# A change to a kernel

A Trainium2 kernel in raw Bass. Each change is traced through the code before it is run; then its result is given, and at the end why.

## The inputs

From the reference program:

~~~python
D_MODEL = 2048
BATCH = 1
SEQ = 256
DEPTH = 2
N_MIXERS = 4
HEAD_DIM = 128
N_HEADS = D_MODEL // HEAD_DIM
N_KV_HEADS = 4
GROUP = N_HEADS // N_KV_HEADS
INNER = N_HEADS * HEAD_DIM
KV_WIDTH = N_KV_HEADS * HEAD_DIM
IDX_HEADS = 16
IDX_DIM = 64
DSA_TOPK = 256
MOBA_BLOCK = 256
MOBA_TOPK = 3
RET_HEADS = 8
RET_QK_DIM = D_MODEL // RET_HEADS
RET_V_DIM = 2 * RET_QK_DIM
RET_INNER = RET_HEADS * RET_V_DIM
RET_CHUNK = 128
Q_BLOCK = 128
ROPE_THETA = 10000.0
EPS = 1e-6
NEG = -1e30
A_WIDTHS = (INNER, KV_WIDTH, KV_WIDTH, INNER, IDX_HEADS * IDX_DIM, IDX_DIM, IDX_HEADS)
B_WIDTHS = (INNER, KV_WIDTH, KV_WIDTH, INNER)
C_WIDTHS = (RET_HEADS * RET_QK_DIM, RET_HEADS * RET_QK_DIM, RET_INNER, RET_INNER)
D_WIDTHS = (INNER, INNER, INNER, INNER, N_HEADS)
DEPTH_2 = 1
N_MEM = 256
MIX_W = D_MODEL // 2
GLA_HEADS = 4
GLA_DV = MIX_W // GLA_HEADS
GLA_DK = GLA_DV // 2
GLA_RANK = 16
GLA_TAU = 16.0
GLA_CHUNK = 64
SB_HEADS = 8
SB_DH = MIX_W // SB_HEADS
SB_BLOCK = 128
def setup_inputs(seed=0):
    out = dict(first_inputs(seed))
    for name, value in second_inputs(seed + 1).items():
        if name != "x":
            out[name + "_2"] = value
    return out
def setup_inputs(seed=0):
    import zlib
    import numpy as np
    out = dict(_drawn_inputs(seed))
    spreads = {}
    factors = {'a_q_norm': 8.0,
     'a_k_norm': 8.0,
     'b_norm': 8.0,
     'b_q_norm': 8.0,
     'b_k_norm': 8.0,
     'attn_norm_2': 9.866,
     'gla_b_a_2': 4.2,
     'gla_out_norm_2': 64.0,
     'sb_q_norm_2': 200.0,
     'sb_k_norm_2': 200.0,
     'mem_norm_2': 108.352,
     'mem_q_norm_2': 26.526,
     'mem_k_norm_2': 94.482,
     'ffn_norm_2': 32.421}
    for name, (base, spread) in spreads.items():
        noise = np.random.default_rng([zlib.crc32(name.encode()), seed]).standard_normal(out[name].shape)
        drawn = base * np.exp(spread * noise) if base else spread * noise
        out[name] = __import__('jax').numpy.asarray(drawn.astype(out[name].dtype))
    for name, factor in factors.items():
        out[name] = (out[name] * factor).astype(out[name].dtype)
    return out
~~~

## The kernel

This version passes the check below. Parts that the changes do not touch are left out, as marked.

~~~python
from contextlib import ExitStack
import numpy as np
import concourse.bass as bass
from concourse import mybir
F32 = mybir.dt.float32
F32R = mybir.dt.float32r
I32 = mybir.dt.int32
ALU = mybir.AluOpType
ACT = mybir.ActivationFunctionType
AX = mybir.AxisListType
P = 128
T = 256
TT = T // P
D = 2048
KT = D // P
NB = 512
KC = 4
RAW = 2
SPL = 4
LEAD = 3
HD = 128
# ... lines 22 to 26 left out
SCALE = float(HD) ** -0.5
N_KEEP = T // 4
IDX_HEADS, IDX_DIM = 16, 64
W0 = P + T
RSQRT_SEED = 1597463007.0
A_COLS = dict(q=0, k=2048, v=2560, gate=3072, qi=5120, ki=6144)
F_FF = 5632
FF_PARTS = ((0, 4), (4, 4), (8, 3))
GLA_HEADS, GLA_DK, GLA_DV, GLA_CHUNK, GLA_TAU = 4, 128, 256, 64, 16.0
SB_HEADS, MEM_HEADS, MEM_DH = 8, 4, 256
# ... lines 37 to 43 stand in the diff
        self.k, self.reg = k, None
    def __call__(self, d=0):
        v = self.k + d
        return v if self.reg is None else self.reg + v
    def step(self, n=1):
        self.k += n
# ... lines 50 to 86 left out
def program(nc, io, out):
    ctx = ExitStack()
    with ctx:
        base = (nc.sbuf_base + 63) // 64 * 64
        top = [base]
        def at(name, shape, offset, dt=F32):
            return nc.alloc_sbuf_tensor_at(name, shape, dt, offset=offset)
        def sb(name, shape, dt=F32):
# ... lines 95 to 101 left out
        def sem(name):
            return ctx.enter_context(nc.semaphore(name))
        N_GAINS = 5 * KT + 6
        MEM_Q, MEM_K, SB_Q, SB_K = 5 * KT, 5 * KT + 2, 5 * KT + 4, 5 * KT + 5
# ... lines 106 to 115 left out
        ident_t = sb("ident", [P, P])
        ident = ident_t[:]
        ends = sb("ends", [P, 2])
        gains = sb("gains", [P, N_GAINS])
# ... lines 120 to 127 left out
        rope_q = sb("rope_q", [P, 2, TT, HD])
# ... lines 129 to 136 left out
        K = 1024
        kT = area("kT", [P, GROUPS, T], 0)
        v_nat = area("v_nat", [P, TT, GROUPS * HD], 4 * K)
        proj = area("proj", [P, TT, NB], 8 * K)
        rot = area("rot", [P, TT, NB], 12 * K)
# ... lines 142 to 149 left out
        qiT = at("qiT", [P, IDX_HEADS // 2, T], a1_at)
        kiT = at("kiT", [P, T], a1_at + 8 * K)
        ki2 = at("ki2", [P, TT, P], a1_at + 9 * K)
        rope64 = at("rope64", [P, 2, TT, IDX_DIM], a1_at + 10 * K)
# ... lines 154 to 157 left out
        def area2(name, shape, offset, dt=F32):
            n = 4
            for s in shape[1:]:
                n *= s
            assert arena2 + offset + n <= nc.sbuf_usable_end, (name, arena2 + offset + n, nc.sbuf_usable_end)
            return at(name, shape, arena2 + offset, dt)
        a1_hi_end, a1_lo_end = a1_at + 8 * K, a1_at + 24 * K
        sq = area2("squares", [P, 7, P], 42 * K + 512)
        cum64, after64, after, ones, strict, at_most, at_least = (sq[:, n, :] for n in range(7))
        mem_nat = area2("mem_nat", [P, TT, D], 24 * K + 512)
        mkT = area2("mkT", [P, KT // 2, T], 0)
        mv = area2("mv", [P, TT, 1024], 8 * K)
        mqT = area2("mqT", [P, KT // 2, T], 16 * K)
        pre = area2("pre", [P, TT, NB], 24 * K)
        pre_t = area2("pre_t", [P, TT, NB], 28 * K)
        m_probs = area2("m_probs", [P, 2, TT, T], 32 * K)
        m_probsT = area2("m_probsT", [P, 2, TT, T], 36 * K)
        stat = area2("stat", [P, 4, 8], 40 * K)
        mem_ss = area2("mem_ss", [P, TT], 41 * K)
        mem_rstd = area2("mem_rstd", [P, TT], 41 * K + 32)
        gq = area2("gq", [P, TT, NB], 24 * K)
        gk = area2("gk", [P, TT, NB], 28 * K)
        gv = at("gv", [P, TT, 1024], a1_hi_end)
        gr = at("gr", [P, TT, 1024], a1_lo_end)
# ... lines 182 to 208 left out
        pre_q = at("pre_q", [P, TT, NB], base_x)
# ... lines 210 to 216 left out
        x_mid = nc.dram_tensor("x_mid", (P, TT, D), F32, kind="Internal").ap()
        x_new = area("x_new", [P, 2, TT, NB], 0)
        row_sq2 = at("row_sq2", [P, TT, D], a1_at)
# ... lines 220 to 226 stand in the diff
            return range(2 * p, 2 * p + 2)
        def chunk_loads(c, d):
            n = 16 * ((c.k + d) // RAW + 1)
# ... lines 230 to 232 left out
        G = [[bank(f"gemm{b}_{t}") for t in range(TT)] for b in range(2)]
        M = [bank("turn0"), bank("turn1")]
        L = bank("logits")
        O = bank("mixed")
        raw_in = [sem(f"raw_in{s}") for s in range(RAW)]
        hi_done, lo_done, chunk_done = sem("hi_done"), sem("lo_done"), sem("chunk_done")
        block_read = sem("block_read")
        m_full, m_hi, m_free = sem("m_full"), sem("m_hi"), sem("m_free")
# ... lines 241 to 246 stand in the diff
        rot_ready = sem("rot_ready")
        max_ready, probs_ready = sem("max_ready"), sem("probs_ready")
        gate_ready, silu_ready = sem("gate_ready"), sem("silu_ready")
        relu_ready = sem("relu_ready")
        xn_kept = sem("xn_kept")
        squares_ready = sem("squares_ready")
        gains_free = sem("gains_free")
        out_done = sem("out_done")
        for_act, from_act = sem("for_act"), sem("from_act")
        for_pe = sem("for_pe")
        sig_ready = sem("sig_ready")
        mem_in, small_in, x_kept, x_back = sem("mem_in"), sem("small_in"), sem("x_kept"), sem("x_back")
        x_final = sem("x_final")
        phase_done = sem("phase_done")
# ... lines 261 to 266 left out
        wA, wAo, wB, wBo = (chunks_of(io[n][0]) for n in ("a_w_in", "a_w_out", "b_w_in", "b_w_out"))
# ... lines 268 to 273 left out
        def _(sp):
            c = Count()
            def load(view, kc, col, width=NB):
# ... lines 277 to 279 left out
                sp.dma_start(raw[:, s, :, 0:width], view[:, kc, :, bass.ds(col, width)]).then_inc(raw_in[s], 16)
                c.step()
            def load_block(view, col, width=NB):
                for kc in range(KT // KC):
                    load(view, kc, col, width)
# ... lines 285 to 293 stand in the diff
                if w is wB:
                    load_block(w, cols["k"])
                    load_block(w, cols["v"])
                for j in loop(sp, 0, GROUPS, {c: 8}):
                    load_block(w, cols["q"] + j * NB)
                    load_block(w, cols["gate"] + j * NB)
                for b, kc in ORDER_12:
                    load(w_out, kc, b * NB)
            for b in range(2):
                load_block(w_in, IN_COLS["mq"] + b * NB)
            for b in range(4):
                load_block(w_kv, b * NB)
# ... lines 306 to 346 left out
        def _(pool):
# ... lines 348 to 353 left out
            ):
                pool.dma_start(dst, src).then_inc(const_in, 16)
# ... lines 356 to 358 left out
            pool.dma_start(qk_gain[:, 0, :], io["b_q_norm"][0].partition_broadcast(P)).then_inc(table_in, 16)
            pool.dma_start(qk_gain[:, 1, :], io["b_k_norm"][0].partition_broadcast(P)).then_inc(table_in, 16)
# ... lines 361 to 363 left out
            pool.dma_start(sq[:], io["c_squares"][:, 1:, :]).then_inc(small_in, 16)
            for t in range(TT):
                pool.dma_start(mem_nat[:, t, :], io["mem"][0, t * P:(t + 1) * P, :]).then_inc(mem_in, 16)
            pool.wait_ge(phase_done, 2)
            pool.dma_start(w_a2[:], io["w_a2"][0]).then_inc(small_in, 16)
            pool.dma_start(b_a[:], io["b_a"][0].partition_broadcast(P)).then_inc(small_in, 16)
            pool.dma_start(g_gain[:], io["gla_norm"][0].partition_broadcast(P)).then_inc(small_in, 16)
# ... lines 371 to 373 left out
        def _(act):
            c, m, mh = Count(), Count(), Count()
            nb, s_max, s_gate = Count(), Count(), Count()
            def split_hi(d=0):
                k = c.k + d
                n = chunk_width(c, d)
                act.wait_ge(raw_in[k % RAW], chunk_loads(c, d))
                if k >= SPL:
                    act.wait_ge(chunk_done, c(d + 1 - SPL))
                act.activation(w_hi[:, k % SPL, :, 0:n], raw[:, k % RAW, :, 0:n], ACT.Copy).then_inc(hi_done, 1)
            def ahead():
                if c.reg is not None or c.k + LEAD < N_CHUNKS:
                    split_hi(LEAD)
                c.step()
            def turned_hi(buf, k0, gain=None):
                act.wait_ge(m_full, m(1))
                src = M[m.k % 2][:].rearrange("p (k t) -> p k t", k=2)
# ... lines 391 to 399 left out
            def exps():
# ... lines 401 to 405 left out
                                          bias=row[:, 1, 2 * (h % HPG) + t:2 * (h % HPG) + t + 1], scale=SCALE,
                                          accum_out=row[:, 2, 2 * (h % HPG) + t:2 * (h % HPG) + t + 1])
                last.then_inc(probs_ready, 1)
# ... lines 409 to 416 stand in the diff
                (gain_rows[64:80, :], io["ffn_norm_2"][0].rearrange("(k p) -> k p", p=P)),
                (gain_rows[MEM_Q:MEM_Q + 2, :], io["mem_q_norm"][0].rearrange("(k p) -> k p", p=P)),
                (gain_rows[MEM_K:MEM_K + 2, :], io["mem_k_norm"][0].rearrange("(k p) -> k p", p=P)),
# ... lines 420 to 432 stand in the diff
            last.then_inc(squares_ready, 1)
            def relu_heads(p):
                for h in score_heads(p):
                    act.wait_ge(m_full, m(1))
                    act.activation(relus[:, h % 2, :], M[m.k % 2][:, 0:W0], ACT.Relu).then_inc(relu_ready, 1)
# ... lines 438 to 449 stand in the diff
                act.activation(silu_g[:], silu_g[:], ACT.Silu).then_inc(silu_ready, 1)
                s_gate.step()
            def turn(with_heads, with_blocks, b0, scoring=False):
                for p in range(8):
                    if with_blocks:
                        ahead()
                    if with_heads and p < 4:
                        exps()
                    if with_heads and 1 <= p <= 4:
                        skip_turned()
# ... lines 460 to 467 stand in the diff
                        nb.step(2)
            def tail_heads(b0):
                for p in range(4):
                    exps()
                    if p:
                        skip_turned()
                    yield
                skip_turned()
# ... lines 476 to 621 left out
            def sb_steps():
                def soft_part(pair, h):
                    act.wait_ge(l_full, 4 * GROUPS * 2 + MEM_HEADS + 3 * TT + 2 * pair + h + 1)
                    seq(act.activation(soft_p[:, h, :], L[:, 0:W0], ACT.Abs))
                    seq(act.activation(soft_p[:, h, :], soft_p[:, h, :], ACT.Exp, scale=-1.0))
                    answered(act.activation(soft_p[:, h, :], soft_p[:, h, :], ACT.Ln, bias=1.0))
                def weights(h):
                    asked()
                    answered(act.activation(stick[:, h, :], stick[:, h, :], ACT.Exp))
                for pair in range(SB_HEADS // 2):
                    yield
                    yield
                    soft_part(pair, 0)
                    yield
                    yield
                    soft_part(pair, 1)
                    weights(0)
                    yield
                    yield
                    weights(1)
                    yield
                    yield
                    skip_turned(2)
                    turned_hi(1, 8 + 2 * pair)
            steps = mem_steps()
            for b in range(7):
                blocks(1, steps=steps)
            for _ in steps:
                pass
# ... lines 651 to 656 stand in the diff
                if b == 2:
                    steps = late_start()
                blocks(1, steps=steps)
            branch_beside(steps)
            def merged_steps():
                for b in range(4):
                    for _ in range(8 if b == 0 else 6 if b == 1 else 0):
# ... lines 664 to 700 left out
        def _(v):
# ... lines 702 to 707 left out
            def split_lo(d=0):
                k = c.k + d
                v.wait_ge(hi_done, c(d + 1))
                n = chunk_width(c, d)
                v.tensor_tensor(w_lo[:, k % SPL, :, 0:n], raw[:, k % RAW, :, 0:n],
                                w_hi[:, k % SPL, :, 0:n].bitcast(F32), ALU.subtract).then_inc(lo_done, 1)
            def ahead():
                if c.reg is not None or c.k + LEAD < N_CHUNKS:
                    split_lo(LEAD)
                c.step()
            def read_block(dst, width=NB, rows=rstd):
                v.wait_ge(chunk_done, c())
                for t in range(TT):
                    last = v.tensor_scalar(dst[:, t, 0:width], G[nb.k % 2][t][:, 0:width], rows[:, t:t + 1], None,
                                           ALU.mult)
                    if t == TT - 1:
                        last.then_inc(block_read, 1)
                    nb.step(t)
                v.wait_ge(block_read, nb())
            def turned_lo(buf, k0, gain=None):
                v.wait_ge(m_full, m(1))
                v.wait_ge(m_hi, mh(1))
                src = M[m.k % 2][:].rearrange("p (k t) -> p k t", k=2)
# ... lines 731 to 739 left out
                last.then_inc(m_free, 1)
                m.step()
                mh.step()
            def turned_copy(dst):
                v.wait_ge(m_full, m(1))
                v.tensor_copy(dst, M[m.k % 2][:, 0:dst.free_size()]).then_inc(m_free, 1)
                m.step()
# ... lines 747 to 759 left out
            def norm_heads(buf, hd, n, tmp=None, then=None):
                tmp = rope_t[:] if tmp is None else tmp
                seq(v.tensor_tensor(tmp, buf, buf, ALU.mult))
                ms = newton[:, 3, 0:n]
                ms3 = ms.rearrange("p (t h) -> p t h", t=TT)
                seq(v.tensor_reduce(ms3, heads_of(tmp, hd), AX.X, ALU.add))
                rsqrt(ms, ms, hd, n)
                by = ms3[:, :, :, None].to_broadcast([P, TT, n // TT, hd])
                last = v.tensor_tensor(heads_of(buf, hd), heads_of(buf, hd), by, ALU.mult)
                seq(last) if then is None else last.then_inc(then, 1)
            def rotate(dst, src, table, hd):
                n, h = src.shape[2] // hd, hd // 2
                s4, d4 = heads_of(src, hd), heads_of(dst, hd)
                t4 = heads_of(rope_t[:, :, 0:src.shape[2]], hd)
                cos, sin = (table[:, i, :, None, :].to_broadcast([P, TT, n, hd]) for i in range(2))
                v.tensor_tensor(t4, s4, cos, ALU.mult)
                v.tensor_tensor(d4[:, :, :, 0:h], s4[:, :, :, h:hd], sin[:, :, :, 0:h], ALU.mult)
                seq(v.tensor_tensor(d4[:, :, :, h:hd], s4[:, :, :, 0:h], sin[:, :, :, h:hd], ALU.mult))
                v.tensor_tensor(dst, dst, rope_t[:, :, 0:src.shape[2]], ALU.add).then_inc(rot_ready, 1)
                s_rot.step()
# ... lines 780 to 813 left out
            def score(p):
                for h in score_heads(p):
                    v.wait_ge(relu_ready, s_relu(1))
                    s_relu.step()
                    prev = cmask if h == 0 else score_sum
                    for t in range(TT):
                        cols = slice(t * P, t * P + P * (t + 1))
                        last = v.scalar_tensor_tensor(out=score_sum[:, cols], in0=relus[:, h % 2, cols],
                                                      scalar=wi[:, t, h:h + 1], in1=prev[:, cols],
                                                      op0=ALU.mult, op1=ALU.add)
                    last.then_inc(m_free, 1)
                    m.step()
                    v.wait_ge(m_free, m())
            def keep_largest(t):
                cols = slice(t * P, t * P + P * (t + 1))
                for _ in range(N_KEEP // 8):
                    seq(v.max(top8[:], score_sum[:, cols]))
                    seq(v.match_replace(score_sum[:, cols], top8[:], score_sum[:, cols], TAKEN))
                seq(v.tensor_scalar(score_sum[:, cols], score_sum[:, cols], TAKEN / 2, NEG, ALU.is_gt, ALU.mult))
                seq(v.tensor_tensor(sel_mask[:, cols], score_sum[:, cols], cmask[:, cols], ALU.add))
# ... lines 834 to 836 left out
            def turn(with_heads, with_blocks, b0, scoring=False):
                for p in range(8):
                    if with_blocks and p == 4:
# ... lines 840 to 851 stand in the diff
                        if 1 <= p <= 4:
# ... lines 853 to 858 stand in the diff
                        turned_lo(1, b0)
                        turned_lo(1, b0 + 2)
                    if with_blocks and p == 7:
                        for i in range(2):
                            turned_copy(qT[:, 2 * i:2 * i + 2, :].rearrange("p h t -> p (h t)"))
                        read_gate()
            def read_query():
                v.wait_ge(chunk_done, c())
                for t in range(TT):
                    last = v.tensor_scalar(proj[:, t, :], G[nb.k % 2][t][:], rstd[:, t:t + 1], None, ALU.mult)
# ... lines 869 to 896 left out
            def project_out(gain, steps, then=None, back=False):
                for p in range(16):
# ... lines 899 to 916 left out
                    for b in range(3):
                        if p == TURN_AT[b] + 1:
                            turn_sum(b, gain)
            def last_sum(gain):
                yield
                yield
                turn_sum(3, gain)
# ... lines 924 to 934 stand in the diff
            v.wait_ge(squares_ready, 1)
# ... lines 936 to 969 stand in the diff
                    next(steps, None)
                read_block(proj)
                norm_heads(proj[:], HD, TT * HPG)
                rotate(rot[:], proj[:], rope_k, HD)
                for _ in range(4):
                    ahead()
                    next(steps, None)
                for _ in steps:
                    pass
                read_block(v_nat)
                for i in range(2):
                    turned_copy(kT[:, 2 * i:2 * i + 2, :].rearrange("p h t -> p (h t)"))
            def buffers_free():
                v.tensor_copy(newton[:, 3, 14:15], ident[:, 0:1]).then_inc(phase_done, 1)
# ... lines 984 to 999 left out
            def block_of(dst, width=NB, rows=rstd, steps=iter(())):
                for _ in range(4):
                    ahead()
                    next(steps, None)
                read_block(dst, width, rows)
            def turned_scaled(dst, cols):
                v.wait_ge(m_full, m(1))
                src = M[m.k % 2][:].rearrange("p (k t) -> p k t", k=2)
                for i in range(2):
                    last = v.tensor_scalar(dst[:, i, :], src[:, i, :], cols[i], None, ALU.mult)
                last.then_inc(m_free, 1)
                m.step()
            def gain_cols(first):
                return [gains[:, first + i:first + i + 1] for i in range(2)]
            def memory_steps():
                yield from last_sum(2)
# ... lines 1016 to 1021 stand in the diff
            for _ in range(4):
                ahead()
                next(steps, None)
            v.wait_ge(x_kept, 16)
            read_block(pre_q[:])
            for _ in range(4):
                ahead()
# ... lines 1029 to 1054 stand in the diff
                    yield
                    v.wait_ge(l_full, l(1))
                    l.step()
                    seq(v.tensor_reduce(stat[:, 0, 0:2], L[:].rearrange("p (t m) -> p t m", t=TT), AX.X, ALU.max))
                    ask(v.tensor_scalar(stat[:, 1, 0:2], stat[:, 0, 0:2], -MEM_DH ** -0.5, None, ALU.mult))
# ... lines 1060 to 1077 left out
            def merge(at_col, first, final=False):
# ... lines 1079 to 1086 left out
                if not first:
                    v.wait_ge(block_read, nb())
                    last = v.tensor_tensor(x[:, :, at_col], x[:, :, at_col], b_tmp[:], ALU.add)
                    last.then_inc(for_pe, 1) if final else seq(last)
# ... lines 1091 to 1101 left out
            def gla_steps():
                ask(v.tensor_copy(stat2[:], ga[:, 0, 0:1]))
                yield
                v.wait_ge(m_full, m(1))
                v.tensor_copy(gaT[:], M[m.k % 2][0:16, 0:T]).then_inc(m_free, 1)
                m.step()
                v.wait_ge(small_in, 64)
                for t in range(TT):
# ... lines 1110 to 1118 left out
                    v.scalar_tensor_tensor(out=log_a[:], in0=log_a[:], scalar=0.0, in1=e_in[:], op0=ALU.min,
                                           op1=ALU.subtract).then_inc(for_pe, 1)
                    yield
                    yield
                    v.wait_ge(m_full, m(1))
                    ask(v.tensor_copy(decay[:, t].rearrange("p h e -> p (h e)"), M[m.k % 2][:, 0:2 * GLA_HEADS]))
                    answer()
                    v.tensor_scalar(decay2[:], stat2[:], 1.0, None, ALU.mult).then_inc(m_free, 1)
# ... lines 1127 to 1134 left out
                    v.tensor_tensor(gk[:, t, :], gk[:, t, :], e_neg[:], ALU.mult).then_inc(for_pe, 1)
# ... lines 1136 to 1140 left out
                    v.wait_ge(m_full, m(1))
                    s4 = sT[:].rearrange("p (h t) -> p h t", h=GLA_HEADS)
                    bound = [b[:, None, :].to_broadcast([P, GLA_HEADS, P]) for b in (at_most, at_least)]
                    v.tensor_tensor(s4, M[m.k % 2][:].rearrange("p (h t) -> p h t", h=GLA_HEADS), bound[0],
                                    ALU.min).then_inc(m_free, 1)
                    m.step()
                    v.wait_ge(m_free, m())
                    v.tensor_tensor(s4, s4, bound[1], ALU.max).then_inc(for_pe, 1)
                    for half in range(2):
# ... lines 1150 to 1153 left out
                        for pair in range(2):
                            v.wait_ge(m_full, m(1))
                            for i in range(2):
                                h, src = 2 * pair + i, M[m.k % 2][:, i * GLA_DV:(i + 1) * GLA_DV]
# ... lines 1158 to 1163 left out
                            last.then_inc(m_free, 1)
                            m.step()
                            v.wait_ge(m_free, m())
# ... lines 1167 to 1181 left out
                    v.tensor_tensor(gr4, gr4, g_out[:], ALU.mult).then_inc(for_pe, 1)
# ... lines 1183 to 1187 left out
            def sb_steps():
                def keep(h):
# ... lines 1190 to 1198 left out
                    v.tensor_tensor(diag, diag, strict[:, None, :].to_broadcast([P, 2, P]), ALU.mult).then_inc(for_pe, 1)
                def weights(h):
# ... lines 1201 to 1207 left out
                    v.tensor_tensor(diag, diag, strict[:, None, :].to_broadcast([P, 2, P]), ALU.mult).then_inc(for_pe, 1)
# ... lines 1209 to 1247 left out
            for dst in (gv, gr):
                for b in range(2):
                    block_of(dst[:, :, b * NB:(b + 1) * NB], steps=steps)
            for _ in steps:
                pass
            branch_beside(gla_steps(), True)
            v.tensor_scalar(sb_gain[:, 0:1], gains[:, SB_Q:SB_Q + 1], HD ** -0.5, None, ALU.mult)
            seq(v.tensor_copy(sb_gain[:, 1:2], gains[:, SB_K:SB_K + 1]))
            steps = gr_steps()
            for b in range(2):
                for nat in (sq_nat, sk_nat):
                    sb_block(nat[:, 4 * b:4 * b + 4], steps)
# ... lines 1260 to 1271 stand in the diff
            branch_beside(steps, False)
            def merged_steps():
                for b in range(4):
                    for _ in range(8 if b == 0 else 6 if b == 1 else 0):
# ... lines 1276 to 1284 left out
                v.wait_ge(m_free, m())
                v.tensor_copy(stat4[:], ident[:, 0:1]).then_inc(phase_done, 1)
# ... lines 1287 to 1291 left out
            for b0, n in FF_PARTS:
# ... lines 1293 to 1330 left out
                for b in range(4):
                    if n == 4:
                        add_down(b, n)
                    else:
                        add_down(b, n, block_read if b < 2 else x_final)
                        if b < 2:
                            v.wait_ge(block_read, nb())
                            v.tensor_copy(stat4[:], ident[:, 0:1]).then_inc(x_final, 1)
        @block.tensor
        def _(pe):
# ... lines 1341 to 1362 left out
            def gemm(buf, n_kc=KT // KC, width=NB, k0=0, steps=iter(())):
                dst = bank_for_block()
                for kc in range(n_kc):
                    chunk(buf, kc, n_kc, dst, width, k0)
                    next(steps, None)
            def turned_bank():
                if m.k >= 2:
                    pe.wait_ge(m_free, m(-1))
                m.step()
                return M[(m.k - 1) % 2]
            def turn_two(src, f0):
# ... lines 1374 to 1378 left out
                last.then_inc(m_full, 1)
            def turn_rot(n=4):
                pe.wait_ge(rot_ready, s_rot(1))
                s_rot.step()
                for i in range(0, n, 2):
                    turn_two(rot, i)
            def logits(r, g):
                if l.k >= 1:
                    pe.wait_ge(l_free, l())
                if r == 0:
                    pe.wait_ge(m_free, m())
# ... lines 1390 to 1395 left out
            def turn_probs(r):
# ... lines 1397 to 1401 left out
                last.then_inc(m_full, 1)
            def mix(r, g, later):
                pe.wait_ge(m_free, m(-later))
# ... lines 1405 to 1413 left out
            def score(p):
                for h in score_heads(p):
                    dst = turned_bank()
                    side = slice(IDX_DIM * (h % 2), IDX_DIM * (h % 2) + IDX_DIM)
                    for t in range(TT):
                        last = pe.matmul(dst[:, t * P:t * P + P * (t + 1)], qiT[side, h // 2, t * P:(t + 1) * P],
                                         kiT[side, 0:P * (t + 1)], start=True, stop=True)
                    last.then_inc(m_full, 1)
            def turn(with_heads, with_blocks, g, scoring=False):
                for p in range(8):
                    if with_blocks:
# ... lines 1425 to 1427 left out
                    if with_heads:
# ... lines 1429 to 1432 left out
                        if 2 <= p <= 5:
                            mix(p - 2, g, 0 if p == 5 else 1)
                        if p == 6:
# ... lines 1436 to 1443 stand in the diff
                for p in range(6):
                    if p < 4:
                        logits(p, g)
# ... lines 1447 to 1459 left out
            def project_out(order, late, steps):
                read, banks = nb(), {}
                for p, (b, kc) in enumerate(order):
                    if p == late:
                        for _ in steps:
                            pass
                        pe.wait_ge(m_free, m())
# ... lines 1467 to 1469 left out
                    next(steps, None)
                    if p in TURN_AT:
                        turn_sum(TURN_AT.index(p), read + TURN_AT.index(p) + 1)
            def last_sum():
                read = nb(-1)
                yield
                turn_sum(3, read)
# ... lines 1477 to 1495 stand in the diff
                dst = turned_bank()
                for t in range(TT):
# ... lines 1498 to 1508 stand in the diff
                gemm(0, steps=steps)
                turn_rot()
                turn(False, True, 0, scoring=(layer == 0))
# ... lines 1512 to 1514 left out
            s_op = Count()
            def operand():
                pe.wait_ge(for_pe, s_op(1))
                s_op.step()
            def turn_all(src, n):
                for h in range(n // 2):
                    turn_two(src, 2 * h)
            def memory_steps():
                yield from last_sum()
                pe.wait_ge(mem_in, 16 * TT)
                for h in range(KT // 2):
                    turn_two(mem_nat, 2 * h)
                    if h % 2:
                        yield
# ... lines 1529 to 1542 stand in the diff
                for h in range(MEM_HEADS):
                    pe.wait_ge(l_free, l())
                    for t in range(TT):
                        for e in range(2):
                            last = pe.matmul(L[:, t * T:(t + 1) * T], mqT[:, 2 * h + e, t * P:(t + 1) * P],
                                             mkT[:, 2 * h + e, :], start=(e == 0), stop=(e == 1))
# ... lines 1549 to 1558 left out
                    last.then_inc(m_full, 1)
                    yield
                    pe.wait_ge(m_free, m())
# ... lines 1562 to 1567 left out
                    last.then_inc(m_full, 1)
                    yield
            def branch_beside(ready, steps, k0=0, to_end=True):
                pe.wait_ge(m_free, ready)
# ... lines 1572 to 1577 left out
            def gla_steps():
# ... lines 1579 to 1581 left out
                last.then_inc(m_full, 1)
                yield
                pe.wait_ge(m_free, m())
                pe.wait_ge(small_in, 64)
                for t in range(TT):
# ... lines 1587 to 1595 left out
                    last.then_inc(m_full, 1)
# ... lines 1597 to 1605 left out
                    for nat in (gq, gk):
# ... lines 1607 to 1609 left out
                        last.then_inc(m_full, 1)
                    yield
                    pe.wait_ge(m_free, m())
# ... lines 1613 to 1616 left out
                    last.then_inc(m_full, 1)
# ... lines 1618 to 1621 left out
                    for half in range(2):
                        n = 2 * t + half
                        rows = slice(half * GLA_CHUNK, (half + 1) * GLA_CHUNK)
                        if n:
                            pe.wait_ge(m_free, m())
# ... lines 1627 to 1635 left out
                        if n < 3:
                            for pair in range(2):
                                dst = turned_bank()
                                for i in range(2):
                                    h = 2 * pair + i
                                    last = pe.matmul(dst[:, i * GLA_DV:(i + 1) * GLA_DV], kd[rows, h * P:(h + 1) * P],
                                                     gv[rows, t, h * GLA_DV:(h + 1) * GLA_DV], start=True, stop=True)
                                last.then_inc(m_full, 1)
                        if half == 0:
                            yield
                    l.step()
# ... lines 1647 to 1654 stand in the diff
            def sb_steps():
                def turn_head(h):
                    dst = turned_bank()
                    for n, nat in enumerate((sq_nat, sk_nat)):
                        for t in range(TT):
                            last = pe.transpose(dst[:, n * T + t * P:n * T + (t + 1) * P], nat[:, h, t, :], ident)
                    last.then_inc(m_full, 1)
                def scores(i, later):
                    pe.wait_ge(m_free, m(-later))
# ... lines 1664 to 1673 left out
                for pair in range(SB_HEADS // 2):
# ... lines 1675 to 1696 left out
                    last.then_inc(m_full, 1)
                    yield
            steps = mem_steps(nb())
            gemm(0, width=16, steps=steps)
            for b in range(6):
                gemm(0, steps=steps)
            for _ in steps:
# ... lines 1704 to 1706 left out
            gemm(0, steps=steps)
            for _ in steps:
                pass
# ... lines 1710 to 1715 stand in the diff
            steps = late_start()
            for b in range(4):
                gemm(0, steps=steps)
            branch_beside(ready, steps)
            def merged_steps():
                for b in range(4):
                    for _ in range(7 if b == 0 else 6 if b == 1 else 0):
                        yield
                    operand()
# ... lines 1725 to 1736 left out
            for b0, n in FF_PARTS:
# ... lines 1738 to 1748 left out
                def last_mid():
                    turn_mid(-1)
                    yield
                    pe.wait_ge(m_free, m())
# ... lines 1753 to 1768 left out
def kernel(**inputs):
# ... lines 1770 to 1772 left out
    arrays, io = {}, {}
    named = {name: np.ascontiguousarray(inputs[key]) for name, key in _INS.items()}
    named.update(constants())
    for name, a in named.items():
        arrays[f"in_{name}"] = a
        io[name] = nc.dram_tensor(f"in_{name}", a.shape, mybir.dt.from_np(a.dtype), kind="ExternalInput").ap()
# ... lines 1779 to 1782 left out
~~~

## The check

Each version is built for the chip and then run in the instruction-level simulator with its race detector on. The run must end, and the outputs must be finite and agree with the reference within bounds. A version can fail by a data race, a semaphore race, a deadlock, NaN or inf, wrong values, a read of memory that it has not written, or a refusal by the build. The simulator fills memory that was never written with NaN and refuses most reads of bytes that still belong to an earlier tile.

## Change 1, to the kernel above

~~~diff
--- before.py
+++ after.py
@@ -37,7 +37,7 @@
 MIX_KC = 1024 // P // KC
 IN_COLS = dict(gq=0, gk=512, gv=1024, gr=2048, ga=3072, sq=3088, sk=4112, sv=5136, mq=6160, gates=7184)
 BIG = 3e38
-NARROW = {2: 80, 37: 16}
+NARROW = {0: 80, 37: 16}
 B_COLS = dict(q=0, k=2048, v=2560, gate=3072)
 class Count:
     def __init__(self, k=0):
@@ -220,7 +220,7 @@
         junk = area("junk", [P, 2, TT, NB], 8 * K)
         row_sq = area("row_sq", [P, TT, D], 0)
         gain_rows = area("gain_rows", [N_GAINS, P], 20 * K)
-        N_CONST, N_FIRST = 6, 10
+        N_CONST, N_GAIN_LOADS = 6, 8
         def chunk_width(c, d):
             return NARROW.get((c.k + d) // KC, NB) if c.reg is None else NB
         def score_heads(p):
@@ -241,6 +241,7 @@
         l_full, l_free = sem("l_full"), sem("l_free")
         o_full, o_free = sem("o_full"), sem("o_free")
         first_in = sem("first_in")
+        gains_in = sem("gains_in")
         const_in, x_in, table_in = sem("const_in"), sem("x_in"), sem("table_in")
         a_seq = sem("a_seq")
         v_seq = sem("v_seq")
@@ -285,9 +286,9 @@
             sp.dma_start(ident_t[:], io["c_squares"][:, 0, :]).then_inc(first_in, 16)
             for t in range(TT):
                 sp.dma_start(x[:, t, :], io["x"][0, t * P:(t + 1) * P, :]).then_inc(x_in, 16)
+            load_block(wA, A_COLS["ki"], 80)
             for b in range(2):
                 load_block(wA, A_COLS["qi"] + b * NB)
-            load_block(wA, A_COLS["ki"], 80)
             for name in ("k", "v"):
                 load_block(wA, A_COLS[name])
             for cols, w, w_out in ((A_COLS, wA, wAo), (B_COLS, wB, wBo)):
@@ -409,8 +410,8 @@
                 s_max.step()
             def skip_turned(n=1):
                 m.step(n)
+            act.dma_start(gain_rows[0:16, :], io["a_norm"][0].rearrange("(k p) -> k p", p=P)).then_inc(first_in, 16)
             for dst, src in (
-                (gain_rows[0:16, :], io["a_norm"][0].rearrange("(k p) -> k p", p=P)),
                 (gain_rows[16:32, :], io["b_norm"][0].rearrange("(k p) -> k p", p=P)),
                 (gain_rows[32:48, :], io["attn_norm_2"][0].rearrange("(k p) -> k p", p=P)),
                 (gain_rows[48:64, :], io["mem_norm_2"][0].rearrange("(k p) -> k p", p=P)),
@@ -420,13 +421,16 @@
                 (gain_rows[SB_Q:SB_Q + 1, :], io["sb_q_norm"]),
                 (gain_rows[SB_K:SB_K + 1, :], io["sb_k_norm"]),
             ):
-                act.dma_start(dst, src).then_inc(first_in, 16)
-            for d in range(LEAD):
-                split_hi(d)
+                act.dma_start(dst, src).then_inc(gains_in, 16)
             skip_turned()
             act.wait_ge(m_free, m())
             for h in range(KT // 2):
                 turned_hi(0, 2 * h, 0)
+                if h == 4:
+                    split_hi(0)
+            skip_turned()
+            for d in range(1, LEAD):
+                split_hi(d)
             act.wait_ge(x_in, 16 * TT)
             for t in range(TT):
                 last = act.activation(row_sq[:, t, :], x[:, t, :], ACT.Square, accum_out=ss[:, t:t + 1])
@@ -438,12 +442,16 @@
                     m.step()
             for p in range(12):
                 ahead()
-            skip_turned(5)
+            skip_turned(3)
             for p in range(8):
                 ahead()
-                if p >= 5:
-                    relu_heads(p - 5)
-            relu_heads(3)
+                if p == 2:
+                    skip_turned(2)
+                if 1 <= p <= 4:
+                    relu_heads(p - 1)
+                if p == 7:
+                    relu_heads(4)
+            relu_heads(5)
             skip_turned(2)
             def gate():
                 act.wait_ge(gate_ready, s_gate(1))
@@ -460,8 +468,8 @@
                     if with_heads and p == 6:
                         turned_hi(1, b0)
                         turned_hi(1, b0 + 2)
-                    if scoring and 1 <= p <= 4:
-                        relu_heads(p + 3)
+                    if scoring and 1 <= p <= 2:
+                        relu_heads(p + 5)
                     if with_blocks and p == 7:
                         skip_turned(2)
                         gate()
@@ -651,6 +659,7 @@
             branch_beside(gla_steps())
             steps = gr_steps()
             def late_start():
+                yield
                 yield
                 yield from sb_steps()
             for b in range(6):
@@ -840,12 +849,10 @@
                         read_query()
                     if with_blocks:
                         ahead()
-                    if scoring and 1 <= p <= 4:
-                        score(p + 3)
-                    if with_blocks and p == 5:
-                        rotate(rot[:], proj[:], rope_q, HD)
-                    if scoring and p in (5, 6):
-                        keep_largest(p - 5)
+                    if scoring and 1 <= p <= 2:
+                        score(p + 5)
+                    if scoring and p in (2, 3):
+                        keep_largest(p - 2)
                     if with_heads:
                         if p < 4:
                             soft(p)
@@ -853,6 +860,8 @@
                             turned_copy(probsT[:, (p - 1) % 2, :])
                         if 2 <= p <= 5:
                             weigh(p - 2)
+                    if with_blocks and p == 5:
+                        rotate(rot[:], proj[:], rope_q, HD)
                     if with_blocks and p == 4:
                         norm_heads(proj[:], HD, TT * HPG)
                     if with_heads and p == 6:
@@ -924,11 +933,16 @@
                 rsqrt(rstd[:], ss[:], D, TT)
                 yield
             v.memset(ss_part[:], 0.0)
-            for d in range(LEAD):
-                split_lo(d)
-            turned_copy(gains[:])
+            turned_copy(gains[:, 0:KT])
             for h in range(KT // 2):
                 turned_lo(0, 2 * h, 0)
+                if h == 4:
+                    split_lo(0)
+            v.wait_ge(m_full, m(1))
+            v.tensor_copy(gains[:, KT:N_GAINS], M[m.k % 2][:, KT:N_GAINS]).then_inc(m_free, 1)
+            m.step()
+            for d in range(1, LEAD):
+                split_lo(d)
             v.wait_ge(const_in, 16 * N_CONST)
             gain_tables()
             v.tensor_copy(newton[:, 3, 15:16], rope[:, 0, 0, 0:1]).then_inc(gains_free, 1)
@@ -936,34 +950,39 @@
             rsqrt(rstd[:], ss[:], D, TT)
             for _ in range(4):
                 ahead()
-            read_block(proj)
-            rotate(rot[:], proj[:], rope64, IDX_DIM)
-            for _ in range(4):
-                ahead()
-            for i in range(2):
-                turned_copy(qiT[:, 2 * i:2 * i + 2, :].rearrange("p h t -> p (h t)"))
-            read_block(proj)
-            rotate(rot[:], proj[:], rope64, IDX_DIM)
-            for _ in range(4):
-                ahead()
-            for i in range(2):
-                turned_copy(qiT[:, 4 + 2 * i:6 + 2 * i, :].rearrange("p h t -> p (h t)"))
             read_block(proj, width=80)
             v.tensor_scalar(wi[:], proj[:, :, IDX_DIM:80], IDX_HEADS ** -0.5 * IDX_DIM ** -0.5, None, ALU.mult)
             rotate(ki2[:, :, 0:IDX_DIM], proj[:, :, 0:IDX_DIM], rope64, IDX_DIM)
             v.wait_ge(rot_ready, s_rot())
             v.tensor_copy(ki2[:, :, IDX_DIM:P], ki2[:, :, 0:IDX_DIM]).then_inc(rot_ready, 1)
             s_rot.step()
+            for b in range(2):
+                for p in range(4):
+                    ahead()
+                    if p == 2 and b == 0:
+                        turned_copy(kiT[:])
+                    if p == 2 and b == 1:
+                        for i in range(2):
+                            turned_copy(qiT[:, 2 * i:2 * i + 2, :].rearrange("p h t -> p (h t)"))
+                read_block(proj)
+                rotate(rot[:], proj[:], rope64, IDX_DIM)
             def index_steps():
                 yield
-                yield
-                yield
-                turned_copy(kiT[:])
-                for p in range(4):
-                    yield
-                    if p == 0:
-                        yield
-                    score(p)
+                score(0)
+                yield
+                for i in range(2):
+                    turned_copy(qiT[:, 4 + 2 * i:6 + 2 * i, :].rearrange("p h t -> p (h t)"))
+                score(1)
+                yield
+                score(2)
+                yield
+                score(3)
+                yield
+                yield
+                yield
+                score(4)
+                yield
+                score(5)
             def keys_and_values(steps):
                 for _ in range(4):
                     ahead()
@@ -1016,6 +1035,8 @@
                 yield
                 for h in range(KT // 2):
                     turned_lo(1, 2 * h, 3)
+                    if h == 3:
+                        norm_heads(pre_q[:], MEM_DH, 2 * TT, pre_t[:], for_pe)
                     if h % 2:
                         yield
             steps = memory_steps()
@@ -1029,26 +1050,31 @@
                 next(steps, None)
             for _ in steps:
                 pass
-            norm_heads(pre_q[:], MEM_DH, 2 * TT, pre_t[:], for_pe)
             answer()
             rsqrt(mem_rstd[:], mem_ss[:], D, TT)
             read_block(pre[:])
-            for i in range(2):
-                turned_scaled(mqT[:, 2 * i:2 * i + 2, :], gain_cols(MEM_Q))
             norm_heads(pre[:], MEM_DH, 2 * TT, pre_t[:], for_pe)
-            for b in range(2):
-                for _ in range(4):
-                    ahead()
+            def take_turned(dst, h0, gain):
                 for i in range(2):
-                    if b == 0:
-                        turned_scaled(mqT[:, 4 + 2 * i:6 + 2 * i, :], gain_cols(MEM_Q))
-                    else:
-                        turned_scaled(mkT[:, 2 * i:2 * i + 2, :], gain_cols(MEM_K))
-                read_block(pre[:], rows=mem_rstd)
-                norm_heads(pre[:], MEM_DH, 2 * TT, pre_t[:], for_pe)
-            block_of(mv[:, :, 0:NB], rows=mem_rstd)
-            for i in range(2):
-                turned_scaled(mkT[:, 4 + 2 * i:6 + 2 * i, :], gain_cols(MEM_K))
+                    turned_scaled(dst[:, h0 + 2 * i:h0 + 2 * i + 2, :], gain_cols(gain))
+            for p in range(4):
+                ahead()
+                if p == 1:
+                    take_turned(mqT, 0, MEM_Q)
+            take_turned(mqT, 4, MEM_Q)
+            read_block(pre_q[:], rows=mem_rstd)
+            norm_heads(pre_q[:], MEM_DH, 2 * TT, pre_t[:], for_pe)
+            for p in range(4):
+                ahead()
+                if p == 3:
+                    take_turned(mkT, 0, MEM_K)
+            read_block(pre[:], rows=mem_rstd)
+            norm_heads(pre[:], MEM_DH, 2 * TT, pre_t[:], for_pe)
+            for p in range(4):
+                ahead()
+                if p == 3:
+                    take_turned(mkT, 4, MEM_K)
+            read_block(mv[:, :, 0:NB], rows=mem_rstd)
             block_of(mv[:, :, NB:2 * NB], rows=mem_rstd)
             def mem_steps():
                 for h in range(MEM_HEADS):
@@ -1260,12 +1286,11 @@
                     norm_sb(nat[:, 4 * b:4 * b + 4])
                 if b == 0:
                     v.tensor_copy(stat3[:], ident[:, 0:1]).then_inc(for_pe, 1)
-                    sb = sb_steps()
-                    ahead()
-                    steps = sb
-                    for _ in range(3):
+                    steps = sb_steps()
+                    for p in range(4):
                         ahead()
-                        next(steps, None)
+                        if p >= 2:
+                            next(steps, None)
                     read_block(sv_nat[:, :, 0:NB])
                 else:
                     block_of(sv_nat[:, :, NB:2 * NB], steps=steps)
@@ -1436,8 +1461,8 @@
                             pe.wait_ge(o_free, o())
                             turn_two(o_gated, 0)
                             turn_two(o_gated, 2)
-                    if scoring and p < 4:
-                        score(p + 4)
+                    if scoring and p < 2:
+                        score(p + 6)
                     if with_blocks and p == 7:
                         turn_rot()
             def tail_heads(g):
@@ -1477,19 +1502,15 @@
                 yield
                 pe.wait_ge(m_free, m())
                 yield
-            pe.wait_ge(first_in, 16 * N_FIRST)
-            pe.transpose(turned_bank()[:, 0:N_GAINS], gain_rows[:], ident[0:N_GAINS, 0:N_GAINS]).then_inc(m_full, 1)
+            pe.wait_ge(first_in, 32)
+            pe.transpose(turned_bank()[:, 0:KT], gain_rows[0:KT, :], ident[0:KT, 0:KT]).then_inc(m_full, 1)
             pe.wait_ge(x_in, 16 * TT)
             for h in range(KT // 2):
                 turn_two(x, 2 * h)
-            pe.wait_ge(m_free, m())
-            gemm(0)
-            gemm(0)
-            turn_rot()
-            gemm(0, width=80)
-            turn_rot()
-            def index_steps():
-                yield
+            pe.wait_ge(gains_in, 16 * N_GAIN_LOADS)
+            pe.transpose(turned_bank()[:, 0:N_GAINS], gain_rows[:], ident[0:N_GAINS, 0:N_GAINS]).then_inc(m_full, 1)
+            pe.wait_ge(m_free, m(-1))
+            def index_keys():
                 yield
                 pe.wait_ge(rot_ready, s_rot(2))
                 s_rot.step(2)
@@ -1498,11 +1519,27 @@
                     last = pe.transpose(dst[:, t * P:(t + 1) * P], ki2[:, t, :], ident)
                 last.then_inc(m_full, 1)
                 yield
-                yield
+            def index_queries():
+                yield
+                turn_rot()
+                yield
+            def index_steps():
                 pe.wait_ge(m_free, m())
-                for p in range(4):
+                score(0)
+                yield
+                turn_rot()
+                for p in range(1, 4):
                     score(p)
                     yield
+                yield
+                yield
+                score(4)
+                yield
+                score(5)
+                yield
+            gemm(0, width=80)
+            gemm(0, steps=index_keys())
+            gemm(0, steps=index_queries())
             for layer in range(2):
                 steps = last_sum() if layer else index_steps()
                 gemm(0, steps=steps)
@@ -1529,14 +1566,17 @@
             steps = memory_steps()
             gemm(0, steps=steps)
             gemm(0, steps=steps)
-            operand()
-            turn_all(pre_q, 4)
-            for b in range(4):
-                pe.wait_ge(m_free, m(-2 if b == 0 else 0) if b == 0 else m())
-                gemm(1)
-                if b < 3:
-                    operand()
-                    turn_all(pre, 4)
+            def turn_normed(*at):
+                for p in range(4):
+                    if p in at:
+                        operand()
+                        turn_all((pre_q, pre)[turned_normed.k % 2], 4)
+                        turned_normed.step()
+                    yield
+            turned_normed = Count()
+            pe.wait_ge(m_free, m())
+            for at in ((0, 3), (2,), (2,), ()):
+                gemm(1, steps=turn_normed(*at))
             def mem_steps(mv_read):
                 pe.wait_ge(m_free, m())
                 pe.wait_ge(block_read, mv_read)
@@ -1647,8 +1687,9 @@
                     o.step()
                     yield
                     yield
-                    operand()
+                    s_op.step()
             def gr_steps():
+                pe.wait_ge(for_pe, s_op())
                 for h in range(4):
                     turn_two(gr, 2 * h)
                     yield
@@ -1710,6 +1751,7 @@
             ready = m()
             gemm(0)
             def late_start():
+                yield
                 yield
                 operand()
                 yield from sb_steps()
~~~

### Trace

1. The hunks in order.
   - `NARROW` moves width 80 from block 2 to block 0.
   - `N_FIRST` goes; `N_GAIN_LOADS = 8` and semaphore `gains_in` come.
   - SP loads `ki` before `qi`.
   - ACT: `a_norm` alone on `first_in`, the rest on `gains_in`; `split_hi(0)` sits after h = 4; relu schedule and skips change (5 to 3, then a 2).
   - ACT `turn` relus at p 1..2; `late_start` gains a yield.
   - V `turn`: scores 6 and 7, `keep_largest` at p 2, 3, and `rotate` after the head work.
   - V start: `gains` copied in two parts, `ki` block first, new `index_steps`.
   - V memory: `norm_heads(pre_q, ..., pre_t, for_pe)` moves inside `memory_steps` at h == 3; the `pre`/`pre_q` buffers alternate.
   - V `sb_steps` pacing.
   - PE: matching scores, two-part gain transpose, `index_keys`, `index_queries`, `turn_normed`, `s_op.step()`, `late_start`.

2. Gain loads. Nine DMAs fed `gain_rows`, plus `ident`, which made 10. Now `ident` and `a_norm` make 32 on `first_in`, and eight others make 128 on `gains_in`. Both waits ask for the full total, so all data has landed. The second transpose is turn k = 9 in `M[1]`. V has m = 1 + 8 = 9 and reads `M[1][:, KT:N_GAINS]`. ACT counts 1 + 8 + 1 = 10. PE then waits `m_free >= 9`, which covers all eight turned pieces of x. V's `turned_lo` reads `gains[:, 0:16]` after `m_hi`, which ACT signals only after its own `m_free >= 1` wait. That closes.

3. Can `split_lo(0)` after h = 4 deadlock? ACT does `turned_hi` h = 4, then `split_hi(0)`, which needs only `raw_in[0]`. V does `turned_lo` h = 4, then waits `hi_done >= 1`. PE's turn for h = 5 (k = 6) needs `m_free >= 5`, given at h = 3. No cycle.

4. Keys. Block 0 is 80 wide. V raises `rot_ready` to 2. PE takes the keys after chunk 5 (k = 10, `M[0]`, `m_full` 11). V copies `kiT` at p == 2 of block 1; its `split_lo(9)` needs ACT's `chunk_done >= 6`, which PE has given. First queries: `rot_ready` 3, `m_full` 12 and 13, copied at p == 2 of block 2. The next write of `rot` follows `m_full` 13, so PE has finished reading it.

5. Scores. PE turns: score(0) ends at `m_full` 15, queries at 17, score(1) 19, score(2) 21, score(3) 23, score(4) 25, score(5) 27, key turn 29. ACT: 10 + 3 = 13, relu 0 to 15, skip to 17, relus 1..5 to 27, skip to 29. V: 13, 15, 17, 19, 21, 23, 25, 27, 29. All agree. Last case: score(5) on PE needs `m_free` 25 from V's score(4), after `split_lo(22)`. ACT's `split_hi(22)` needs `chunk_done` 19, given before PE's score(4). In `turn`, scores 6 and 7 end at 33 on all three engines. `relus[:, h % 2]` is rewritten only after the turn two back was freed. This closes.

6. `rotate` moved in V's `turn` after `weigh` at p == 5. PE asks for it only at p == 7, so no earlier consumer waits for it.

7. The memory hunk. V's `memory_steps` has two yields and one after the sum in `last_sum`, then one more; so the first four `next` calls reach no h. `read_block(pre_q[:])` follows. The second four run h = 0,1; 2,3; 4,5; 6,7. Thus `pre_q` holds its data when the norm runs at h == 3, in the sixth call. Its own input is sound.

8. What does that norm write? `seq(v.tensor_tensor(tmp, buf, buf, ALU.mult))` with `tmp = pre_t[:]`. The declarations are `pre_t = area2("pre_t", [P, TT, NB], 28 * K)` and `mem_nat = area2("mem_nat", [P, TT, D], 24 * K + 512)`, both relative to `arena2`. `pre_t` covers bytes 28672 to 32768. `mem_nat` covers 25088 to 41472, with t = 0 on 25088 to 33280. So `pre_t` lies on `mem_nat[:, 0, 896:1920]`.

9. Is `mem_nat` still needed at h == 3? PE runs `for h in range(KT // 2): turn_two(mem_nat, 2 * h)`. The turn of h = 4 starts at column 1024, that is byte 25088 + 4096 = 29184, inside `pre_t`. Turns 5 and 6 are inside too; turn 7 (columns 1792 to 2047) partly. Before the change the norm stood after `for _ in steps: pass`, so V had waited for every `m_full` of the eight turns.

10. Does any wait order PE's h = 4 read with the write? Before the norm V has waited only for the `m_full` of h = 3. PE's h = 4 turn takes a bank with `pe.wait_ge(m_free, m(-1))`, satisfied by the release of h = 2; h = 5 needs that of h = 3, which V gives just before the norm. Neither waits for the norm, and the norm waits for neither. Chunk progress adds nothing: V's splits run three chunks ahead, and PE's turns in that group need no split that comes after the norm. Read and write of the same SBUF bytes are unordered.

11. The turn of h = 6 waits for V's release of h = 4, which follows the norm in V's stream, so it reads squares of `pre_q` instead of memory rows: columns 1536 and up are also wrong in value. That shows no hidden safe order exists. The Trainium skill's overview says engines are independent and that unsynced concurrent access to one memory is a real hazard.

12. Remaining places. `turn_normed` takes pre_q, pre, pre_q, pre at (0, 3), 2, 2, four turns, matching V's four norms. `s_op.step()` drops a wait that `pe.wait_ge(for_pe, s_op())` restores before `gr` is turned. The extra `late_start` yield appears on both ACT and PE, and V defers its first step to p 2.

13. Weighing: the starting part closes. The `pre_t` write over live `mem_nat` is met on every schedule: unordered at h = 4 and 5, and overwritten data at h = 6 and 7. The unordered pair comes first, and the race detector watches it. The forecast is a data race between V's `pre_t` write and PE's `mem_nat` reads.

Verdict before the run: it fails with a data race (chance of passing: 4 in 100).

### Result

The version failed with a data race.

~~~text
RaceCondition: Single-core race (core 0)
READ(mem_nat_90) without proper synchronization with prior op WRITE(pre_t_95) which is DVE instruction #997, but this READ is only synchronized with DVE instructions through #994.
Prior Instruction I-4683 : DVE TensorTensor out=[dt.float32@pre_t_95_set:[[1024, 128], [1, 1024]]] in=[dt.float32@pre_q_132_set:[[1024, 128], [1, 1024]], dt.float32@pre_q_132_set:[[1024, 128], [1, 1024]]] op=AluOpType.mult  update:S[v_seq]++1
Current Instruction I-9678 :  PE Matmult wait:S[m_free]>=118 out=[dt.float32@turn1_set:[[512, 128], [1, 128]]] in=[dt.float32@ident_57_set:[[128, 128], [1, 128]], dt.float32@mem_nat_90_set+1024:[[4096, 128], [1, 128]]] start_tensor_calc=True stop_tensor_calc=True is_transpose=True tile_size=(128, 128) tile_position=(0, 0) 
~~~

## Trying a fix

Steps 8 to 10 found it. DVE instruction #997 writes `pre_t_95`; the PE read of `mem_nat_90` at element 1024, the h = 4 turn waiting for `m_free` 118, is ordered only through #994. A repair must put the norm after the last `m_full` wait.

~~~diff
--- before.py
+++ after.py
@@ -1036,5 +1036,5 @@
                 for h in range(KT // 2):
                     turned_lo(1, 2 * h, 3)
-                    if h == 3:
+                    if h == 7:
                         norm_heads(pre_q[:], MEM_DH, 2 * TT, pre_t[:], for_pe)
                     if h % 2:
~~~

At h == 7 `turned_lo` has waited for the `m_full` of all eight turns, so every PE read of `mem_nat` precedes the write of `pre_t`. The order of the `for_pe` increments stays the same, and PE asks for the first one only after its own turns. The remaining risk is a second fault behind this one: `pre_q` is now written again for the first `w_kv` block, while the reload into the space of `x` stands in left-out lines. Passing is likelier than not. Chance of passing: 72 in 100.

The patched version passed the check.

The run confirms that the reported race is gone, and the check finds no other; the patched version was not run on a chip. It is a cure: the squaring now follows the last `mem_nat` turn. It gives up the norm's overlap with the turns of h = 4 and 5. The cause's "A repair must put the norm after the last `m_full` wait" is too strong, since a scratch range clear of `mem_nat` would also do.

## Why change 1 failed

The deciding rule is that a write may replace bytes whose old contents another engine still reads only if it is ordered after the last such read. That the change breaks it follows from the code's offsets and waits, and the run confirms it. Before the change, the norm stood after `for _ in steps: pass`, and V's waits for the `m_full` of all eight turns, ahead of it, protected these bytes. A chip would be harmed (not run): the turn of h = 6 reads squares in t = 0, and the overview skill page calls unsynced access to one memory a real hazard.

The trace in hindsight. Steps 8 to 10 decided it: the byte overlap, the turns still open, and the missing wait. Step 11 is false in "columns 1536 and up are also wrong in value": the overlap ends at column 1920 and lies in t = 0 only, so of those columns 1536 to 1919 of t = 0 are hit, while 1920 to 2047 and all of t = 1 are intact. The patched version keeps the gain loads, score schedule, `turn_normed` and `late_start` edits, so the check accepts them together; no run tested any of them alone. The h = 6 value fault has no run of its own, and the patched version lacks it.

To carry over. When a call that uses a scratch buffer moves ahead of the drain of another engine's steps, compute the scratch's byte range against every tensor laid over it, and find what orders the write after that engine's last read of the old contents of those bytes.
